# A change to a kernel

A Trainium2 kernel in raw Bass. Each change is traced through the code before it is run; then its result is given, and at the end why.

## The inputs

From the reference program:

~~~python
D_MODEL = 1024
BATCH = 1
SEQ = 512
DEPTH = 1
N_META = 16
GRID_W = 64
NA_WIN_ROWS = 8
NA_WIN_COLS = 16
NA_HEADS = 8
NA_HEAD_DIM = 64
NA_WIDTH = NA_HEADS * NA_HEAD_DIM
GLA_HEADS = 4
GLA_DK = 64
GLA_DV = 128
GLA_KW = GLA_HEADS * GLA_DK
GLA_VW = GLA_HEADS * GLA_DV
GLA_GATE_RANK = 16
GLA_GATE_TAU = 16.0
GLA_CHUNK = 64
MIX_WIDTH = NA_WIDTH + GLA_VW
IN_COLS = 3 * NA_WIDTH + 2 * GLA_KW + 2 * GLA_VW + 2 * GLA_GATE_RANK
D_FF = 2816
CONV_W = 3
RMS_EPS = 1e-6
N_HEADS = 8
HEAD_DIM = 64
ATTN_WIDTH = N_HEADS * HEAD_DIM
IDX_HEADS = 8
IDX_DIM = 64
TOPK_MAX = 256
Q_BLOCK = 128
CONV_CH = 512
CONV_WIDTH = 31
D_FF_2 = -(-8 * D_MODEL // (3 * 256)) * 256
N_MOD = 6
EPS = 1e-6
_drawn_inputs = setup_inputs
def setup_inputs(seed=0):
    out = dict(first_inputs(seed))
    for name, value in second_inputs(seed + 1).items():
        if name != "x":
            out[name + "_2"] = value
    return out
def setup_inputs(seed=0):
    import zlib
    import numpy as np
    out = dict(_drawn_inputs(seed))
    spreads = {}
    factors = {'ffn_conv_b': 3.201,
     'norm_mix_g_2': 8.0,
     'b_dw_2': 23.913,
     'conv_ln_g_2': 37.753,
     'conv_ln_b_2': 39.032,
     'norm_ffn_g_2': 8.0,
     'b_ada_2': 4.335,
     'norm_final_g_2': 7.697}
    for name, (base, spread) in spreads.items():
        noise = np.random.default_rng([zlib.crc32(name.encode()), seed]).standard_normal(out[name].shape)
        drawn = base * np.exp(spread * noise) if base else spread * noise
        out[name] = __import__('jax').numpy.asarray(drawn.astype(out[name].dtype))
    for name, factor in factors.items():
        out[name] = (out[name] * factor).astype(out[name].dtype)
    return out
~~~

## The kernel

This version passes the check below. Parts that the changes do not touch are left out, as marked.

~~~python
import numpy as np
import concourse.bass as bass
from concourse import mybir
from contextlib import ExitStack
F32 = mybir.dt.float32
F32R = mybir.dt.float32r
I32 = mybir.dt.int32
ALU = mybir.AluOpType
ACT = mybir.ActivationFunctionType
AX = mybir.AxisListType
P = 128
D = 1024
KD = D // P
# ... lines 14 to 18 left out
NA_H, DH = 8, 64
# ... lines 20 to 34 left out
ADA_EARLY = 40
VECS = [("mix_pre", 8), ("na_gain", 4), ("gate_bias", 4), ("gla_gain", 1), ("mix_post", 8),
        ("ffn_pre", 8), ("cw", 44 * CONVF), ("cb", 44), ("ffn_post", 8),
        ("mix2", 8), ("w_dw", 4 * CONV_W), ("b_dw", 4), ("ln_g", 4), ("ln_b", 4), ("ffn2", 8),
        ("b_ada", 48), ("final", 8), ("c", 8), ("eps", 1)]
# ... lines 40 to 45 left out
UNITS = [("z", 1), ("q_gl", 2), ("k_gl", 2), ("v_gl", 4), ("mixed", 16), ("w_o", 8), ("ffn_in", 2 * JF), ("ffn_out", 24),
         ("u2", 8), ("qi2", 4), ("ki2", 1), ("q2", 4), ("k2", 4), ("v2", 4),
         ("ga2", 8), ("gb2", 8), ("proj2", 8), ("out2", 8), ("ffn_in2", 2 * JF), ("ffn_out2", 24)]
# ... lines 49 to 56 left out
for _n, _w in UNITS:
    T0[_n] = _at
    _at += {"ffn_out": 8, "ffn_out2": 0, "proj2": 16, "out2": 0}.get(_n, _w)
# ... lines 60 to 94 left out
def build(nc, wstream, ada, hT, vecs, consts, masks, scanm, bias, up, out):
    ctx = ExitStack()
    with ctx:
# ... lines 98 to 113 left out
        ident = sb("ident", [P, P], at); at += 512
# ... lines 115 to 119 left out
        def v(name, k=0, n=1):
            return vec[:, VCOL[name] + k:VCOL[name] + k + n]
        csilu = small[:, 0:8]
        mod = small[:, 8:56]
# ... lines 124 to 158 left out
        GATES = o
# ... lines 160 to 172 left out
        S = sb("S", [P, 2, NCHUNK, 2, DV], arena(GATES))
# ... lines 174 to 176 left out
        rbn = sb("rbn", [P, 8, DH], arena(GATES + 23232))
# ... lines 178 to 182 left out
        FB = 90112
# ... lines 184 to 194 left out
        ada_acc = [sb(f"ada_acc{i}", [P, 1024], arena(FB + 4096 * i)) for i in range(5)]
        ada_in = [sb(f"ada_in{i}", [P, 1024], U_AT + 16384 + 4096 * i if i < 4 else arena(FB + 20480)) for i in range(ADA_RING)]
        ada_late = [sb(f"ada_late{i}", [P, 1024], arena(FB + 4096 * i)) for i in range(2)]
        ada_sum = sb("ada_sum", [P, 1024], arena(FB + 8192))
# ... lines 199 to 221 left out
        rbc = sb("rbc", [P, 8, 64], arena(45568))
# ... lines 223 to 236 left out
        G = ctx.enter_context(nc.psum_tensor("G", [P, 2, 2, 512], F32))
        B4 = ctx.enter_context(nc.psum_tensor("B4", [P, 4, 512], F32))
# ... lines 239 to 266 left out
        def _(sp):
# ... lines 268 to 290 left out
            sp.dma_start(ident[:, :], consts[:, 0:P]).then_inc(s["ident_in"], 16)
# ... lines 292 to 294 left out
            def load_ada(x):
                i = x % ADA_RING
                if x >= ADA_RING:
                    sp.wait_ge(s["ada_used"], x - ADA_RING + 1)
# ... lines 299 to 301 left out
            def load_late(k):
                if k >= 2:
                    sp.wait_ge(s["ada_used"], ADA_EARLY + k - 1)
# ... lines 305 to 333 left out
        def _(pe):
# ... lines 335 to 337 left out
            def sum_first():
                pe.wait_ge(s["act_step"], 2)
                pe.wait_ge(s["gate_low"], 1)
                for x in range(2):
                    for part in range(2):
                        last = pe.matmul(B4[:, x, 0:T // 2], ones_r[:, :], sum1[:, part, x * (T // 2):(x + 1) * (T // 2)],
                                         start=(part == 0), stop=(part == 1))
                last.then_inc(s["ss_ps"], 1)
            def sum_half(norm, half):
                r, W = NORMS[norm]
                sq, _ub, acc = scratch(norm)
# ... lines 349 to 351 left out
                pe.matmul(B4[:, half, 0:hw], ones[:, :], acc[:, cols], start=True, stop=False)
# ... lines 353 to 458 left out
            def by_token(sig, src, i, bank):
                n, t0 = (P, META + P * i) if i < 4 else (META, 0)
                for f in range(4):
                    last = pe.transpose(B4[0:n, bank, f * P:(f + 1) * P], src[:, f, t0:t0 + n], ident[:, :])
# ... lines 463 to 565 left out
            def values_by_token(hp):
                pe.wait_ge(s["evac_done"], T0["mixed"] + MIXED.index(("v", hp)) + 1)
                for i in range(4):
                    pe.transpose(B4[:, 2, i * P:(i + 1) * P], vT[:, hp % 2, META + P * i:META + P * (i + 1)], ident[:, :])
                pe.transpose(B4[0:META, 3, 0:P], vT[:, hp % 2, 0:META], ident[:, :]).then_inc(s["vna_ps"], 1)
# ... lines 571 to 584 left out
            def na_transposes(st):
# ... lines 586 to 592 left out
                    pe.wait_ge(s["meta_pt"], 1)
                for par in range(2):
                    pe.wait_ge(s["na_p"], 2 * st + par + 1)
                    for b in range(nb):
                        pe.transpose(B4[:, 2 + par, b * P:(b + 1) * P],
                                     sc[:, st % 3, par, body + b * P:body + (b + 1) * P], ident[:, :])
                    pe.transpose(B4[0:META, 2 + par, nb * P:(nb + 1) * P], sc[:, st % 3, par, meta:meta + META], ident[:, :])\
                        .then_inc(s["na_t_ps"], 1)
            def na_values(st):
                hp, a = st // 4, st % 4
                c0, W = na_window(a)
                nb = W // 16
                if a == 0 and hp >= 1:
                    pe.wait_ge(s["na_rb"], hp)
                if a == 0 and hp >= 2:
                    pe.wait_ge(s["na_div"], hp - 1)
                if st == 0:
                    pe.wait_ge(s["gln_done"], 3)
                pe.wait_ge(s["vna_done"], hp + 1)
                pe.wait_ge(s["na_pt0"], st + 1)
                pe.wait_ge(s["na_pt1"], st + 1)
                for b in range(nb + 1):
                    n, tile = (P, c0 // 16 + b) if b < nb else (META, 4)
                    for par in range(2):
                        hh = 2 * hp + par
                        last = pe.matmul(G[par * DH:(par + 1) * DH, 1, hp % 2, a * P:(a + 1) * P],
                                         vna[0:n, tile, hh * DH:(hh + 1) * DH], pt[0:n, st % 2, par, b * P:(b + 1) * P],
                                         start=(b == 0), stop=(b == nb))
                last.then_inc(s["na_o_ps"], 1)
            def na_factors(hp):
                pe.wait_ge(s["na_rinv"], hp + 1)
# ... lines 624 to 631 stand in the diff
                for f in range(4):
                    last = pe.transpose(G[:, 0, 1, f * META:(f + 1) * META], metok[:, f * P:(f + 1) * P], ident[0:META, 0:META])
                last.then_inc(s["na_turned"], 1)
            pe.wait_ge(s["gln_done"], 2)
            values_by_token(0)
            for st in range(18):
                ps = na_pieces(st)
                if st < 16:
                    na_scores(st)
                for x in ps[0:1]:
                    piece(x)
                if 1 <= st <= 16:
                    na_transposes(st - 1)
                for x in ps[1:2]:
                    piece(x)
                if 2 <= st <= 17:
                    na_values(st - 2)
                for x in ps[2:3]:
                    piece(x)
                if st in (5, 9, 13, 17):
                    na_factors((st - 5) // 4)
                if st in (5, 9, 13):
                    turned_free(st)
                    values_by_token((st - 1) // 4)
                if st == 12:
                    turned_free(st)
                    for par in range(2):
                        for hp in range(4):
                            last = pe.matmul(B4[0:META, 2 + par, hp * META:(hp + 1) * META],
                                             qna[par * DH:(par + 1) * DH, hp, 0:META],
                                             kna[par * DH:(par + 1) * DH, hp, 0:META], start=True, stop=True)
                    last.then_inc(s["meta_s_ps"], 1)
                if st == 13:
                    pe.wait_ge(s["meta_e"], 1)
                    for hh in range(NA_H):
                        last = pe.transpose(B4[0:META, 3, P + hh * META:P + (hh + 1) * META],
                                            msc[:, hh * META:(hh + 1) * META], ident[0:META, 0:META])
# ... lines 669 to 709 left out
            product(G[:, t % 2, 0:1], n % RING, [(k, k) for k in GLA_FIRST], uhi, ulo, FT0, hw).then_inc(s["tile_half"], 1)
            product(G[:, t % 2, 1:2], n % RING, [(k, k) for k in GLA_FIRST[:4]], uhi, ulo, FT0 + hw, hw, last=False)
            sum_half("mix_post", 0)
            product(G[:, t % 2, 1:2], n % RING, [(k, k) for k in GLA_FIRST[4:]], uhi, ulo, FT0 + hw, hw, first=False)\
                .then_inc(s["unit_used"], 1)
            sum_half("mix_post", 1)
            pe.wait_ge(s["vec_in"], 16)
            keep_running(9)
            def ffn_in(name, group, W):
                def block_ready(k):
                    if name == "ffn_in":
                        sum_step("ffn_pre", k)
                    split_ready(group, k)
                if name == "ffn_in":
                    two_tiles(U0[name], T0[name], block_ready, W=W)
                else:
                    two_tiles_by_steps(U0[name], T0[name], group)
                for i in range(2, 2 * JF):
                    fm_tile(U0[name] + i, T0[name] + i, 0, W)
            def ffn_out(name, before_tile):
                before = 0 if name == "ffn_out" else JF
                def part_ready(k):
                    pe.wait_ge(s["ylow_done"], before + k + 1)
                for c in range(KD - 1):
                    t = T0[name] + c
                    for x in range(3):
                        n = U0[name] + 3 * c + x
                        unit_ready(n)
                        if x == 0:
                            before_tile(t)
                        ks = range(BLK * x, min(BLK * (x + 1), JF))
# ... lines 741 to 747 stand in the diff
                        n = U0[name] + 3 * (KD - 1) + x
                        if half == 0:
                            unit_ready(n)
                            if x == 0:
# ... lines 752 to 760 stand in the diff
                            last = product(G[:, t % 2, 1:2], n % RING, blocks[4:], yhi, ylo, HW, HW, first=False, last=False)
                        else:
                            last = product(G[:, t % 2, half:half + 1], n % RING, blocks, yhi, ylo, HW * half, HW,
                                           first=(x == 0), last=(x == 2))
                        if half == 1:
                            last.then_inc(s["unit_used"], 1)
# ... lines 767 to 778 stand in the diff
            ffn_in("ffn_in", "ffn_pre", FT)
            ffn_out("ffn_out", tile_free)
            def mix2_sums(half):
                r = NORMS["mix2"][0]
                for k in range(KD):
                    if half == 0:
                        pe.wait_ge(s["sqh_done"], k + 1)
                    else:
                        pe.wait_ge(s["sq_done"], KD * r + k + 1)
                    last = pe.matmul(B4[:, half, 0:HW], ones[:, :], sqh[:, half, k, :], start=(k == 0), stop=(k == KD - 1))
                    if k == KD - 1:
                        last.then_inc(s["sq_used"], 1)
                    if half == 1 and k < 4:
                        mod_chunk(2, ada_acc[2], 4 + k)
            mix2_sums(0)
            pe.wait_ge(s["ada_used"], KD * 4)
            mix2_sums(1)
            mod_part(3, ada_acc[3])
            two_tiles_by_steps(U0["u2"], T0["u2"], "mix2")
# ... lines 798 to 804 stand in the diff
            def quarter(name, i, r):
                n, t = U0[name] + i, T0[name] + i
                if r == 0:
                    unit_ready(n)
                    tile_free(t)
                ins = product(G[:, t % 2], n % RING, [(k, k) for k in (2 * r, 2 * r + 1)], uhi, ulo, 0, SEQ,
                              first=(r == 0), last=(r == 3))
                if r == 3:
                    ins.then_inc(s["unit_used"], 1)
# ... lines 814 to 819 stand in the diff
            for i in range(2):
                fm_tile(U0["k2"] + i, T0["k2"] + i, 0, SEQ)
            def early_piece(e):
                quarter(*(("k2", 2 + e // 4) if e < 8 else ("v2", e // 4 - 2)), e % 4)
            for e in range(24):
                b, j = 1 + e // 8, e % 8
                par = j % 2
                if e == 0:
                    pe.wait_ge(s["ki_copied"], 16)
                if e < 4:
                    pe.wait_ge(s["conv31_done"], e + 1)
                else:
                    pe.wait_ge(s["idx_acc"], e - 3)
                pe.matmul(B4[:, e % 4, 0:P * (b + 1)], qi2[par * 64:(par + 1) * 64, j // 2, P * b:P * (b + 1)],
                          ki2[par * 64:(par + 1) * 64, 0:P * (b + 1)], start=True, stop=True)\
                    .then_inc(s["idx_ps"], 1)
                if par:
                    early_piece(e - 1)
                    early_piece(e)
                if e == 7:
                    pe.wait_ge(s["ln_added"], 3)
                    pe.matmul(G[:, 1, 1, :], ones[:, :], lnt[:, 0, :], start=True, stop=True).then_inc(s["ln_ps"], 1)
                if e == 15:
                    pe.wait_ge(s["wi2_done"], 1)
                    pe.wait_ge(s["ln_added"], 6)
                    pe.matmul(G[:, 0, 1, :], ones[:, :], lnt[:, 0, :], start=True, stop=True).then_inc(s["ln_ps"], 1)
            def gate_piece(x):
                quarter(*(("ga2", x // 4) if x < 32 else ("gb2", x // 4 - 8)), x % 4)
            def scores2(r):
                b, m = r // 4, r % 4
                if r >= 1:
                    pe.wait_ge(s["s2_read"], 2 * r)
                else:
                    pe.wait_ge(s["idx_acc"], 24)
                    pe.wait_ge(s["evac_done"], T0["k2"] + 4)
                for par in range(2):
                    last = pe.matmul(B4[:, par, 0:P * (b + 1)], q2[par * 64:(par + 1) * 64, m, P * b:P * (b + 1)],
                                     k2[par * 64:(par + 1) * 64, m, 0:P * (b + 1)], start=True, stop=True)
                last.then_inc(s["s2_ps"], 1)
            def transposes2(r):
                b = r // 4
                for par in range(2):
                    pe.wait_ge(s["p2_done"], 2 * r + par + 1)
                    if r >= 1:
                        pe.wait_ge(s["pt2_done"], 2 * r + par - 1)
                    for c in range(b + 1):
                        last = pe.transpose(G[:, par, 1, c * P:(c + 1) * P], S2[:, 2 * (r % 2) + par, c * P:(c + 1) * P], ident[:, :])
                    last.then_inc(s["t2_ps"], 1)
            def values2(r):
                b, m = r // 4, r % 4
                pe.wait_ge(s["pt2_done"], 2 * r + 2)
                if m == 0 and b >= 1:
                    pe.wait_ge(s["rb_done"], b)
                if m == 0 and b >= 2:
                    pe.wait_ge(s["al_done"], b - 1)
                for c in range(b + 1):
                    for par in range(2):
                        hh = 2 * m + par
                        last = pe.matmul(B4[par * 64:(par + 1) * 64, 2 + b % 2, m * P:(m + 1) * P],
                                         v2[:, c, hh * 64:(hh + 1) * 64], pt2[r % 2][:, par, c * P:(c + 1) * P],
                                         start=(c == 0), stop=(c == b))
                last.then_inc(s["o2_ps"], 1)
            def factors2(b):
                pe.wait_ge(s["rinv2"], b + 1)
# ... lines 884 to 891 stand in the diff
            scores2(0)
            pe.wait_ge(s["lnc_done"], 4)
            pe.wait_ge(s["lnv_read"], 1)
            pe.wait_ge(s["evac_done"], T0["v2"] + 4)
            for i in range(4):
                if i >= 2:
                    pe.wait_ge(s["v2_done"], i - 1)
                for f in range(4):
                    last = pe.transpose(G[:, i % 2, 1, f * P:(f + 1) * P], v2T[:, f, i * P:(i + 1) * P], ident[:, :])
                last.then_inc(s["v2_ps"], 1)
            gate_piece(3)
            pe.wait_ge(s["v2_done"], 4)
            for st in range(19):
                ps = gate_pieces(st)
                if 1 <= st < 16:
                    scores2(st)
                for x in ps[0:2]:
                    gate_piece(x)
                if 1 <= st <= 16:
                    transposes2(st - 1)
                for x in ps[2:4]:
                    gate_piece(x)
                if 2 <= st <= 17:
                    values2(st - 2)
                if st >= 5 and st % 4 == 1:
                    factors2(st // 4 - 1)
                for x in ps[4:]:
                    gate_piece(x)
            for i in range(8):
                n, hi, lo = U0["proj2"] + i, (ch, ah)[i % 2], (cl, al)[i % 2]
                unit_ready(n)
                if i == 0:
                    pe.wait_ge(s["cl_done"], 4)
                    pe.wait_ge(s["evac_done"], T0["proj2"])
                    pe.wait_ge(s["pt2_done"], 32)
                if i == 1:
                    pe.wait_ge(s["al_done"], 4)
                for ct in range(2):
                    t = T0["proj2"] + 2 * i + ct
                    pe.wait_ge(s["evac_done"], t - 3)
                    last = product(G[:, t % 2, (t // 2) % 2:(t // 2) % 2 + 1], n % RING, [(4 * ct + k, k) for k in range(4)],
                                   hi, lo, 0, SEQ)
                last.then_inc(s["unit_used"], 1)
            pe.wait_ge(s["evac_done"], T0["out2"])
            two_tiles(U0["out2"], T0["out2"], lambda k: pe.wait_ge(s["ml_done"], k + 1), mh, ml, W=SEQ)
            for i in range(2, 8):
                n, t = U0["out2"] + i, T0["out2"] + i
                unit_ready(n)
                residual_free("out2", i)
                if i < 7:
                    product(G[:, t % 2], n % RING, [(k, k) for k in range(KD)], mh, ml, 0, SEQ).then_inc(s["unit_used"], 1)
                else:
                    product(G[:, t % 2, 0:1], n % RING, [(k, k) for k in range(KD)], mh, ml, 0, HW).then_inc(s["tile_half"], 1)
                    product(G[:, t % 2, 1:2], n % RING, [(k, k) for k in range(4)], mh, ml, HW, HW, last=False)
                    sum_half("ffn2", 0)
                    product(G[:, t % 2, 1:2], n % RING, [(k, k) for k in range(4, KD)], mh, ml, HW, HW, first=False)\
# ... lines 948 to 954 stand in the diff
            rounded = [0]
            def hi_through(n):
                while rounded[0] <= min(n, NUNIT - 1):
                    m = rounded[0]
                    act.wait_ge(s[f"unit_in{m % RING}"], 16 * (m // RING) + 16)
                    act.activation(whi[:, m % RING, :], raw[:, m % RING, :], ACT.Copy).then_inc(s["unit_hi"], 1)
                    rounded[0] += 1
            def ln_and_exp():
                nc.scalar.preload_act_table_set("natural_log_exp_and_others")
            def square(norm, k, src):
                r, W = NORMS[norm]
                depth = square_depth(norm)
                if k >= depth:
                    if norm in ADDED:
                        act.wait_ge(s["sq_added"], added_before(norm) + k + 1 - depth)
                    else:
                        act.wait_ge(s["sq_used"], KD * unadded(norm) + k - 1)
                act.activation(scratch(norm)[0][:, k % depth, 0:W], src, ACT.Square).then_inc(s["sq_done"], 1)
            def root(norm):
                r, W = NORMS[norm]
                nh, hw = norm_halves(W)
                rstd = scratch(norm)[2]
                if norm in ADDED:
                    act.wait_ge(s["ss_ps"], ADDED.index(norm) + 1)
                else:
                    act.wait_ge(s["sq_used"], KD * (unadded(norm) + 1))
                act.activation(rstd[:, 0:W].rearrange("p (x w) -> p x w", x=nh), B4[:, 0:nh, 0:hw], ACT.Ln,
                               bias=v("eps"), scale=1.0 / D).then_inc(s["ln_done"], 1)
                act.wait_ge(s["ln_done"], r + 1)
                act.activation(rstd[:, 0:W], rstd[:, 0:W], ACT.Exp, scale=-0.5).then_inc(s["rstd_done"], 1)
            def square_half(norm, half, src):
# ... lines 986 to 1006 left out
            def high_step(norm, i):
                k, c0, w = STEPS[i]
                shift = mod[:, k:k + 1] if norm == "mix2" else mod[:, 24 + k:25 + k]
# ... lines 1010 to 1267 left out
            for half in range(2):
# ... lines 1269 to 1276 left out
                if half == 0:
                    act.wait_ge(s["modv_done"], 1)
# ... lines 1279 to 1282 left out
                if half == 0:
                    act.wait_ge(s["ada_used"], ADA_EARLY)
# ... lines 1285 to 1296 left out
            act.wait_ge(s["modv_done"], 1)
# ... lines 1298 to 1448 left out
            residual_tiles("ffn_out2", 3, "final")
        @block.vector
        def _(dve):
            step = [0]
            def link(ins):
                step[0] += 1
                ins.then_inc(s["dve_step"], 1)
                dve.wait_ge(s["dve_step"], step[0])
# ... lines 1457 to 1468 left out
            def low_step(norm, i):
                k, c0, w = STEPS[i]
                shift = mod[:, k:k + 1] if norm == "mix2" else mod[:, 24 + k:25 + k]
                dve.wait_ge(s["uhi_done"], SPLITS[norm] + i + 1)
                dve.scalar_tensor_tensor(ulo[:, k, c0:c0 + w], normed_bank(i)[:, 0:w], shift,
                                         uhi[:, k, c0:c0 + w].bitcast(F32), ALU.add, ALU.subtract).then_inc(s["ulo_done"], 1)
# ... lines 1475 to 1481 left out
            def add_square(norm, k):
                r, W = NORMS[norm]
                sq, _ub, acc = scratch(norm)
# ... lines 1485 to 1489 left out
                dve.tensor_tensor(acc[:, 0:W], sq[:, 0, 0:W] if k == 1 else acc[:, 0:W], sq[:, k % depth, 0:W], ALU.add)\
# ... lines 1491 to 1524 left out
            def gate_in(j):
                b = j % 2
                dve.wait_ge(s["gate_ps"], j + 1)
                dve.tensor_scalar(tx[:, j, :].rearrange("p (x w) -> p x w", x=2), B4[:, 2 * b:2 * b + 2, 0:T // 2],
                                  v("gate_bias", j), None, ALU.add).then_inc(s["gate_x"], 1)
            def gate_scan(j):
# ... lines 1531 to 1536 left out
                dve.tensor_tensor_scan(kend[:, j, flip], scan_keep[:, j // 2, flip], tx[:, j, flip], 0.0,
                                       ALU.mult, ALU.add).then_inc(s["gate_b"], 1)
# ... lines 1539 to 1605 left out
            link(dve.memset(S[:, 1, NCHUNK - 1, :, :], 0.0))
            for i in range(NCHUNK - 1):
                for d, c in ((0, i), (1, NCHUNK - 1 - i)):
# ... lines 1609 to 1612 left out
                    for hp in range(2):
                        dve.scalar_tensor_tensor(S[:, d, to, hp, :], S[:, d, c, hp, :], dec[:, 2 * d + hp, c:c + 1],
                                                 B4[:, 2 * (i % 2) + d, hp * DV:(hp + 1) * DV], ALU.mult, ALU.add)\
# ... lines 1616 to 1618 left out
            link(dve.memset(Amat[:, :, :], 0.0))
            for i in range(5):
# ... lines 1621 to 1624 left out
                for par in range(2):
                    for d in range(2):
                        if d == 1:
                            link(last)
# ... lines 1629 to 1636 left out
            def gla_output(hh):
                dve.wait_ge(s["grs_done"], 1)
                dve.wait_ge(s["sg_done"], 1)
                link(dve.scalar_tensor_tensor(oT[:, hh, :], oT[:, hh, :], v("gla_gain"), grs[:, hh, :],
                                              ALU.mult, ALU.mult))
                dve.tensor_tensor(oT[:, hh, :], oT[:, hh, :], sg[:, hh, :], ALU.mult).then_inc(s["ogl_out"], 1)
            def na_soft(st):
# ... lines 1644 to 1652 left out
                dve.scalar_tensor_tensor(sc[:, b, :, 0:N], B4[:, 0:2, 0:N], DH ** -0.5, biasn[:, hp % 2, :, first:first + N],
                                         ALU.mult, ALU.add).then_inc(s["na_s"], 1)
                dve.wait_ge(s["na_s"], st + 1)
                dve.tensor_reduce(nmx[:, 2 * b:2 * b + 2], sc[:, b, :, 0:N], AX.X, ALU.max, negate=True)\
# ... lines 1657 to 1663 left out
            def na_inverse(hp):
                dve.wait_ge(s["na_p"], 8 * (hp + 1))
                link(dve.reciprocal(rinv, row_sum[:, hp % 2, :]))
                if hp >= 1:
                    dve.wait_ge(s["na_r_ps"], hp)
                dve.tensor_copy(rbn[:, :, :], rinv.unsqueeze(2).broadcast_to([P, 8, DH])).then_inc(s["na_rinv"], 1)
# ... lines 1670 to 1675 left out
            def na_add(hp):
# ... lines 1677 to 1680 left out
                dve.tensor_tensor(a, sqn[:, 0, META:T] if hp == 1 else a, sqn[:, hp % 2, META:T], ALU.add).then_inc(s["na_acc"], 1)
# ... lines 1682 to 1685 left out
            for st in range(18):
# ... lines 1687 to 1693 left out
                if st == 13:
# ... lines 1695 to 1699 left out
                    link(dve.tensor_reduce(mx[0:META], ms, AX.X, ALU.max))
# ... lines 1701 to 1712 left out
                if st == 15:
                    link(dve.tensor_reduce(mx[0:META].rearrange("p (b a) -> p a b", a=2),
                                           ms.rearrange("p (a b) k -> p a b k", a=2), AX.X, ALU.add))
                    link(dve.reciprocal(mx[0:META], mx[0:META]))
# ... lines 1717 to 1727 left out
            dve.tensor_reduce(accn[:, 0:META], sqm[:, :, :].rearrange("p f n -> p n f"), AX.X, ALU.add).then_inc(s["na_acc"], 1)
# ... lines 1729 to 1745 left out
            for k in range(KD + 2):
# ... lines 1747 to 1751 left out
                if 1 <= k <= KD:
                    q = k - 1
                    dve.wait_ge(s["normed"], q + 1)
                    dve.tensor_tensor(h[:, q, FT0:T], h[:, q, FT0:T], ub2[:, q % 2, 0:FT], ALU.add).then_inc(s["h_done"], 1)
# ... lines 1756 to 1770 left out
            link(dve.memset(ag[:, :, FT:FT + 1], 0.0))
            def conv3(p, half):
# ... lines 1773 to 1779 left out
                dve.tensor_scalar(dst, taps[0], w(0), v("cb", half + 2 * p), ALU.mult, ALU.add).then_inc(s["conv_step"], 1)
                dve.wait_ge(s["conv_step"], 4 * p + (2 * half + 1))
                dve.scalar_tensor_tensor(dst, taps[1], w(1), dst, ALU.mult, ALU.add)\
                   .then_inc(s["conv_step"], 1)
                dve.wait_ge(s["conv_step"], 4 * p + (2 * half + 2))
                dve.scalar_tensor_tensor(dst, taps[2], w(2), dst, ALU.mult, ALU.add)\
                   .then_inc(s["conv_done"], 1)
            def gated(p, before):
                x = p % 3
                y, value = (B4[:, p % 2, :], B4[:, p % 2, :]) if before == 0 else (yf[:, x, :], tv[:, x, :])
                dve.tensor_tensor(y, value, tg[:, x, :], ALU.mult).then_inc(s["yf_done"], 1)
                dve.wait_ge(s["yhi_done"], p + (before + 1))
                dve.tensor_tensor(ylo[:, p, :], y, yhi[:, p, :].bitcast(F32), ALU.subtract)\
                   .then_inc(s["ylow_done"], 1)
            for p in range(JF):
                take(p, 0)
                conv3(p, 0)
                take(p, 1)
                conv3(p, 1)
                dve.wait_ge(s["gelu_done"], p + 1)
                gated(p, 0)
            dve.wait_ge(s["ylow_done"], JF)
            dve.wait_ge(s["csilu"], 1)
            def ada_step(x, block, acc):
                k = x % KD
                part = B4[:, 0:2, :].rearrange("p a b -> p (a b)") if x < ADA_EARLY else acc[:, :]
                if x:
                    dve.wait_ge(s["ada_used"], x)
                if k == 0:
                    ins = dve.tensor_scalar(part, block[:, :], csilu[:, k:k + 1], None, ALU.mult)
                else:
# ... lines 1811 to 1816 stand in the diff
                    part = x // KD
                    dve.wait_ge(s[f"ada_in{x % ADA_RING}"], 16 * (x // ADA_RING) + 16)
                    ada_step(x, ada_in[x % ADA_RING], ada_acc[part])
# ... lines 1820 to 1827 stand in the diff
            for half in range(2):
                cols, hcols = slice(HW * half, HW * half + HW), slice(META + HW * half, META + HW * half + HW)
                if half == 0:
                    dve.wait_ge(s["half_step"], HALF_SQUARED["ffn_post"] + 2)
                    factor, added = B4[:, 2, 0:HW], s["h_half"]
                else:
                    dve.wait_ge(s["rstd_done"], NORMS["ffn_post"][0] + 1)
                    dve.wait_ge(s["h_half"], KD)
                    factor, added = G[:, t % 2, 0, 0:HW], s["h_done"]
                for k in range(KD + 1):
                    if k < KD:
                        if k >= 2:
                            dve.wait_ge(added, KD * half + k - 1)
                        dve.scalar_tensor_tensor(G[:, 1 - t % 2, k % 2, 0:HW], m2[:, k, cols], v("ffn_post", k), factor,
                                                 ALU.mult, ALU.mult).then_inc(s["normed"], 1)
                    if k >= 1:
                        q = k - 1
                        dve.wait_ge(s["normed"], KD * (half + 1) + q + 1)
                        dve.tensor_tensor(h[:, q, hcols], h[:, q, hcols], G[:, 1 - t % 2, q % 2, 0:HW], ALU.add)\
                           .then_inc(added, 1)
            normalise("mix2", 0)
            link(dve.memset(z2[:, :, 0:CONV_W - 1], 0.0))
            def gated_u(j):
                dve.wait_ge(s["evac_done"], T0["u2"] + 2 * j + 2)
                x = z2[:, j, CONV_W - 1:CONV_W - 1 + SEQ]
                dve.tensor_tensor(x, x, sgm[:, j % 2, :], ALU.mult).then_inc(s["z_done"], 1)
                dve.wait_ge(s["z_done"], j + 1)
            order = conv_order()
            taps = [op for op in order if op[1] < CONV_W - 1]
# ... lines 1857 to 1864 stand in the diff
                    dve.tensor_scalar(B4[:, j, :], z, w, v("b_dw", j), ALU.mult, ALU.add).then_inc(s["tap_done"], 1)
                    continue
                dve.wait_ge(s["tap_done"], taps.index((j, k - 1)) + 1)
                if k < CONV_W - 1:
                    dve.scalar_tensor_tensor(B4[:, j, :], z, w, B4[:, j, :], ALU.mult, ALU.add).then_inc(s["tap_done"], 1)
                else:
                    dve.scalar_tensor_tensor(cacc[:, j, :], z, w, B4[:, j, :], ALU.mult, ALU.add)\
                       .then_inc(s["conv31_done"], 1)
            def scx(b):
                first = (0, 0, 256, 640)[b]
                return scb[:, first:first + P * (b + 1)]
            def index_score(e):
                b, j = 1 + e // 8, e % 8
                dve.wait_ge(s["relu_done"], e + 1)
                r = B4[:, e % 4, 0:P * (b + 1)]
                w = wi2[:, b, j:j + 1]
                if j == 0:
                    ins = dve.tensor_scalar(scx(b), r, w, None, ALU.mult)
                else:
                    dve.wait_ge(s["idx_acc"], e)
                    ins = dve.scalar_tensor_tensor(scx(b), r, w, scx(b), ALU.mult, ALU.add)
                ins.then_inc(s["idx_acc"], 1)
            def select(b, part):
                x = scx(b)
                if part == 0:
                    dve.wait_ge(s["idx_acc"], 8 * b)
                    diag = x[:, P * b:P * (b + 1)]
                    link(dve.tensor_tensor(diag, diag, caus[:, :], ALU.add))
                link(dve.max(top8, x))
                link(dve.match_replace(x, top8, x, TAKEN))
                if part == 15:
                    link(dve.tensor_scalar(x, x, TAKEN / 2, -1e30, ALU.is_gt, ALU.mult))
# ... lines 1897 to 1899 left out
            def add_groups(src, first):
                dve.tensor_tensor(lnt[:, 0, :], src[:, 0, :], src[:, 1, :], ALU.add).then_inc(s["ln_added"], 1)
                for c in (2, 3):
                    dve.wait_ge(s["ln_added"], first + c - 1)
                    dve.tensor_tensor(lnt[:, 0, :], lnt[:, 0, :], src[:, c, :], ALU.add).then_inc(s["ln_added"], 1)
# ... lines 1905 to 1910 left out
            for j in range(4):
                dve.scalar_tensor_tensor(cacc[:, j, :], G[:, 1, 1, :], -1.0 / CONV_CH, cacc[:, j, :], ALU.mult, ALU.add)\
# ... lines 1913 to 1928 left out
            def soft2(r):
# ... lines 1930 to 1934 left out
                link(dve.scalar_tensor_tensor(ps, ps, 64 ** -0.5, mask, ALU.mult, ALU.add))
                if r >= 2:
                    dve.wait_ge(s["t2_ps"], 2 * r - 2)
                for par in range(2):
                    dve.scalar_tensor_tensor(x[:, par, :], dtab[:, 384 - P * b:384 - P * b + W], 2.0 ** -(2 * m + par + 1), ps[:, par, :],
                                             ALU.mult, ALU.add).then_inc(s["s2_read"], 1)
                dve.wait_ge(s["s2_read"], 2 * r + 2)
                dve.tensor_reduce(nmx[:, 2 * (r % 2):2 * (r % 2) + 2], x, AX.X, ALU.max, negate=True).then_inc(s["nmx2"], 1)
            for st in range(19):
# ... lines 1944 to 1948 left out
                if st >= 4 and st % 4 == 0:
# ... lines 1950 to 1953 left out
                    link(dve.reciprocal(rinv, row_sum[:, b % 2, :]))
                    dve.tensor_copy(rbc[:, :, :], rinv.unsqueeze(2).broadcast_to([P, 8, 64])).then_inc(s["rinv2"], 1)
# ... lines 1956 to 1967 left out
            for i in range(4):
                dve.wait_ge(s["evac_done"], T0["proj2"] + 4 * (i + 1))
                dve.wait_ge(s["sgb_done"], i // 2 + 1)
                for ct in range(2):
                    c = 2 * i + ct
                    dve.tensor_tensor(yab[:, ct, :], yab[:, ct, :], sgb[c // 4][:, c % 4, :], ALU.mult)
                    link(dve.tensor_tensor(yab[:, 2 + ct, :], yab[:, 2 + ct, :], sga[:, c, :], ALU.mult))
                    dve.tensor_tensor(yab[:, ct, :], yab[:, ct, :], yab[:, 2 + ct, :], ALU.add).then_inc(s["mrg_done"], 1)
# ... lines 1976 to 1990 left out
            def add_residual(name, per, scale, norm):
                before = KD * (2 if name == "out2" else 3)
                for c in range(KD - 1):
                    dve.wait_ge(s["unit_used"], U0[name] + per * (c + 1))
                    dve.scalar_tensor_tensor(h[:, c, META:T], G[:, (T0[name] + c) % 2, 0, :], scale(c), h[:, c, META:T],
                                             ALU.mult, ALU.add).then_inc(s["h_done"], 1)
                    if c >= 2:
                        add_square(norm, c - 1)
                add_square(norm, KD - 2)
                c, t = KD - 1, T0[name] + KD - 1
                for half in range(2):
                    cols = slice(META + HW * half, META + HW * half + HW)
                    if half == 0:
                        dve.wait_ge(s["tile_half"], HALVED.index(norm) + 1)
                    else:
                        if norm == "ffn2":
                            norm_step(norm, 0)
                        dve.wait_ge(s["unit_used"], U0[name] + per * KD)
                    dve.scalar_tensor_tensor(h[:, c, cols], G[:, t % 2, half, 0:HW], scale(c), h[:, c, cols],
                                             ALU.mult, ALU.add).then_inc(s["h_half" if half == 0 else "h_done"], 1)
                    if half == 0 and norm == "final":
                        dve.wait_ge(s["h_done"], before + KD - 1)
                        finish(0)
                dve.wait_ge(s["h_done"], before + KD)
            dve.wait_ge(s["modv_done"], 2)
            add_residual("out2", 1, lambda c: mod[:, 16 + c:17 + c], "ffn2")
            normalise("ffn2", 1)
            for p in range(JF):
                dve.wait_ge(s["evac_done"], T0["ffn_in2"] + 2 * p + 2)
                gated(p, JF)
                if 4 <= p <= 18 and p % 2 == 0:
# ... lines 2022 to 2029 stand in the diff
def _columns(w, cols):
    cols = list(cols)
    units = []
    for i in range(0, len(cols), P):
        c = cols[i:i + P]
        u = np.zeros((P, KD, P), np.float32)
        u[:, :, :len(c)] = w[:, c].reshape(KD, P, len(c)).transpose(1, 0, 2)
        units.append(u.reshape(P, KD * P))
    return units
def _deep(w):
    units = []
    for c in range(KD):
        b = np.zeros((24, P, P), np.float32)
        b[:JF] = w[:, c * P:(c + 1) * P].reshape(JF, P, P)
        units += list(b.reshape(3, BLK, P, P).transpose(0, 2, 1, 3).reshape(3, P, BLK * P))
    return units
def _shallow(w, i):
    return w[:, 256 * i:256 * (i + 1)].reshape(4, P, 2, P).transpose(1, 2, 0, 3).reshape(P, BLK * P)
def layout(x):
    f = {k: np.asarray(a) for k, a in x.items()}
    w1, w2 = f["w_in"][0], f["w_in_2"][0]
    o = np.cumsum([0, 512, 512, 512, 256, 256, 512, 512, 32])
    r = lambda a, n=None: range(o[a], o[a + 1])
    stream = _columns(w1, list(r(7)) * 4) + _columns(w1, r(3)) + _columns(w1, r(4)) + _columns(w1, r(5))
    part = {"q": 0, "k": 1, "v": 2, "g": 6}
    for kind, i in MIXED:
        stream += _columns(w1, r(part[kind])[P * i:P * (i + 1)])
    stream += _columns(f["w_o"][0], range(D))
    ffn = [c for j in range(JF) for half in (0, DFF) for c in range(half + P * j, half + P * (j + 1))]
    stream += _columns(f["w_ffn_in"][0], ffn) + _deep(f["w_ffn_out"][0])
    q2, k2, v2, qi, ki, wi, u2, ga, gb = np.cumsum([0, 512, 512, 512, 512, 64, 8, 1024, 1024])
# ... lines 2061 to 2073 left out
    vecs = {"mix_pre": f["norm_mix_pre"], "na_gain": f["na_out_gain"],
# ... lines 2075 to 2078 left out
            "ln_b": f["conv_ln_b_2"], "ffn2": f["norm_ffn_g_2"], "b_ada": f["b_ada_2"],
# ... lines 2080 to 2085 left out
    ident = np.eye(P, dtype=np.float32)
# ... lines 2087 to 2089 left out
    consts = np.ascontiguousarray(np.concatenate([ident, onesm, causal, dist], 1))
# ... lines 2091 to 2128 left out
~~~

## The check

Each version is built for the chip and then run in the instruction-level simulator with its race detector on. The run must end, and the outputs must be finite and agree with the reference within bounds. A version can fail by a data race, a semaphore race, a deadlock, NaN or inf, wrong values, a read of memory that it has not written, or a refusal by the build. The simulator fills memory that was never written with NaN and refuses most reads of bytes that still belong to an earlier tile.

## Change 1, to the kernel above

~~~diff
--- before.py
+++ after.py
@@ -624,8 +624,8 @@
                 if hp >= 1:
                     pe.wait_ge(s["na_div"], hp)
                 for a in range(4):
-                    last = pe.matmul(G[:, 1, (hp + 1) % 2, a * P:(a + 1) * P], rbn[:, 2 * a:2 * a + 2, :], ident[:, :],
-                                     start=True, stop=True)
+                    last = pe.transpose(G[:, 1, (hp + 1) % 2, a * P:(a + 1) * P],
+                                        rbn[:, 2 * a:2 * a + 2, :].rearrange("p a d -> p (a d)"), ident[:, :])
                 last.then_inc(s["na_r_ps"], 1)
             def meta_turn():
                 pe.wait_ge(s["na_o_scaled"], 1)
@@ -741,7 +741,7 @@
                         product(G[:, t % 2], n % RING, [(k - BLK * x, k) for k in ks], yhi, ylo, 0, SEQ,
                                 first=(x == 0), last=(x == 2), ready=(lambda i: part_ready(BLK * x + i)) if c == 0 else None).then_inc(s["unit_used"], 1)
                     if name == "ffn_out" and c in (3, 5):
-                        mod_part((c - 3) // 2, ada_acc[(c - 3) // 2])
+                        mod_turned((c - 3) // 2, ada_acc[(c - 3) // 2], B4[:, 2:4, :])
                 t, norm = T0[name] + KD - 1, "ffn_post" if name == "ffn_out" else "final"
                 for half in range(2):
                     for x in range(3):
@@ -752,9 +752,12 @@
                                 before_tile(t)
                         blocks = [(k - BLK * x, k) for k in range(BLK * x, min(BLK * (x + 1), JF))]
                         if half == 1 and x == 0:
+                            if name == "ffn_out2":
+                                pe.wait_ge(s["mod_read"], 4)
                             product(G[:, t % 2, 1:2], n % RING, blocks[:4], yhi, ylo, HW, HW, last=False)
                             if name == "ffn_out":
                                 pe.wait_ge(s["ada_used"], KD * 3)
+                                pe.wait_ge(s["mod_read"], 2)
                                 for k in range(4):
                                     mod_chunk(2, ada_acc[2], k)
                             sum_half(norm, 0)
@@ -767,12 +770,19 @@
                     if half == 0:
                         last.then_inc(s["tile_half"], 1)
                 sum_half(norm, 1)
+            def mod_turned(part, acc, banks):
+                pe.wait_ge(s["ada_used"], KD * (part + 1))
+                if part == 1:
+                    pe.wait_ge(s["mod_read"], 1)
+                for k in range(KD):
+                    last = pe.transpose(banks[:, k // 4, (k % 4) * P:(k % 4 + 1) * P], acc[:, k * P:(k + 1) * P], ident[:, :])
+                last.then_inc(s["mod_ps"], 1)
             def mod_part(part, acc):
                 pe.wait_ge(s["ada_used"], KD * (part + 1))
                 for k in range(KD):
                     mod_chunk(part, acc, k)
             def mod_chunk(part, acc, k):
-                last = pe.matmul(B4[:, 2 if part < 2 else 3, KD * part + k:KD * part + k + 1],
+                last = pe.matmul(B4[:, 3, KD * part + k:KD * part + k + 1],
                                  acc[:, k * P:(k + 1) * P], ones[:, 0:1], start=True, stop=True)
                 if k == KD - 1:
                     last.then_inc(s["mod_ps"], 1)
@@ -798,7 +808,7 @@
             for i in range(2, 8):
                 fm_tile(U0["u2"] + i, T0["u2"] + i, 0, SEQ)
                 if i == 3:
-                    mod_part(4, ada_acc[4])
+                    mod_turned(4, ada_acc[4], G[:, :, 1, :])
             for i in range(4):
                 fm_tile(U0["qi2"] + i, T0["qi2"] + i, 0, SEQ)
             fm_tile(U0["ki2"], T0["ki2"], 0, SEQ)
@@ -814,6 +824,7 @@
             for i in range(4):
                 fm_tile(U0["q2"] + i, T0["q2"] + i, 0, SEQ)
                 if i == 1:
+                    pe.wait_ge(s["mod_read"], 3)
                     for f in range(4):
                         last = pe.transpose(G[:, 0, 1, 8 * f:8 * f + 8], wi2T[64:72, f * P:(f + 1) * P], ident[64:72, 64:72])
                     last.then_inc(s["wi2_ps"], 1)
@@ -884,8 +895,8 @@
                 if b >= 1:
                     pe.wait_ge(s["al_done"], b)
                 for m in range(4):
-                    last = pe.matmul(B4[:, 2 + (b + 1) % 2, m * P:(m + 1) * P],
-                                     rbc[:, 2 * m:2 * m + 2, :], ident[:, :], start=True, stop=True)
+                    last = pe.transpose(B4[:, 2 + (b + 1) % 2, m * P:(m + 1) * P],
+                                        rbc[:, 2 * m:2 * m + 2, :].rearrange("p a d -> p (a d)"), ident[:, :])
                 last.then_inc(s["r2_ps"], 1)
             for x in range(3):
                 gate_piece(x)
@@ -948,7 +959,7 @@
                         .then_inc(s["unit_used"], 1)
             sum_half("ffn2", 1)
             ffn_in("ffn_in2", "ffn2", SEQ)
-            mod_part(5, ada_sum)
+            mod_turned(5, ada_sum, G[:, :, 1, :])
             ffn_out("ffn_out2", lambda t: residual_free("ffn_out2", t - T0["ffn_out2"]))
         @block.scalar
         def _(act):
@@ -1811,6 +1822,12 @@
                     ins = dve.scalar_tensor_tensor(part if k < KD - 1 else acc[:, :], block[:, :], csilu[:, k:k + 1], part,
                                                    ALU.mult, ALU.add)
                 ins.then_inc(s["ada_used"], 1)
+            def mod_sums(part, banks):
+                dve.wait_ge(s["mod_ps"], part + 1)
+                for x in range(2):
+                    last = dve.tensor_reduce(mod[:, KD * part + 4 * x:KD * part + 4 * x + 4],
+                                             banks[:, x, :].rearrange("p (k m) -> p k m", k=4), AX.X, ALU.add)
+                last.then_inc(s["mod_read"], 1)
             x = 0
             for k in range(1, KD):
                 while x < ada_by(3 * k + 5):
@@ -1820,8 +1837,10 @@
                     x += 1
                 if k < KD - 1:
                     add_square("ffn_post", k)
-            dve.wait_ge(s["mod_ps"], 2)
-            link(dve.tensor_tensor(mod[:, 0:16], B4[:, 2, 0:16], v("b_ada", 0, 16), ALU.add))
+                if k in (4, 6):
+                    mod_sums(k // 2 - 2, B4[:, 2:4, :])
+            dve.wait_ge(s["mod_read"], 2)
+            link(dve.tensor_tensor(mod[:, 0:16], mod[:, 0:16], v("b_ada", 0, 16), ALU.add))
             dve.scalar_tensor_tensor(gm2, mod[:, 8:16], 1.0, v("mix2", 0, 8), ALU.add, ALU.mult).then_inc(s["modv_done"], 1)
             dve.wait_ge(s["modv_done"], 1)
             t = T0["ffn_out"] + KD - 1
@@ -1857,8 +1876,10 @@
             for j, k in order:
                 z, w = z2[:, j, k:k + SEQ], v("w_dw", 4 * k + j)
                 if (j, k) == (2, 0):
-                    dve.wait_ge(s["mod_ps"], 5)
-                    link(dve.tensor_tensor(mod[:, 16:40], B4[:, 3, 16:40], v("b_ada", 16, 24), ALU.add))
+                    mod_sums(4, G[:, :, 1, :])
+                    dve.tensor_tensor(mod[:, 16:32], B4[:, 3, 16:32], v("b_ada", 16, 16), ALU.add)
+                    dve.wait_ge(s["mod_read"], 3)
+                    link(dve.tensor_tensor(mod[:, 32:40], mod[:, 32:40], v("b_ada", 32, 8), ALU.add))
                     dve.scalar_tensor_tensor(gf2, mod[:, 32:40], 1.0, v("ffn2", 0, 8), ALU.add, ALU.mult).then_inc(s["modv_done"], 1)
                 if k == 0:
                     gated_u(j)
@@ -2022,8 +2043,9 @@
                     k = p // 2 - 2
                     dve.wait_ge(s[f"ada_late{k % 2}"], 16 * (k // 2) + 16)
                     ada_step(ADA_EARLY + k, ada_late[k % 2], ada_sum)
-            dve.wait_ge(s["mod_ps"], 6)
-            dve.tensor_tensor(mod[:, 40:48], B4[:, 3, 40:48], v("b_ada", 40, 8), ALU.add).then_inc(s["modv_done"], 1)
+            mod_sums(5, G[:, :, 1, :])
+            dve.wait_ge(s["mod_read"], 4)
+            dve.tensor_tensor(mod[:, 40:48], mod[:, 40:48], v("b_ada", 40, 8), ALU.add).then_inc(s["modv_done"], 1)
             dve.wait_ge(s["modv_done"], 3)
             add_residual("ffn_out2", 3, lambda c: mod[:, 40 + c:41 + c], "final")
             finish(1)
~~~

### Trace

1. Hunks in order.
   - `na_factors`: identity matmul becomes `pe.transpose` of `rbn` into `G[:, 1, (hp+1)%2]`.
   - `ffn_out`, c = 3 and 5: `mod_turned` on `ada_acc[0]`, `ada_acc[1]` into `B4[:, 2:4, :]`.
   - Last tile: PE waits `mod_read` 4 (ffn_out2) and 2 (ffn_out).
   - New `mod_turned`; `mod_chunk` always uses B4 bank 3.
   - u2, i = 3: part 4 goes to `G[:, :, 1, :]`.
   - q2, i = 1: PE waits `mod_read` 3.
   - `factors2`: transpose of `rbc` into B4 bank 2 + (b+1)%2.
   - After ffn_in2: part 5 goes to `G[:, :, 1, :]`.
   - DVE: new `mod_sums`, called after k = 4, after k = 6, at conv step (2, 0), and after the last `gated`; the bias adds of columns 0:16, 32:40 and 40:48 become in place.

2. `na_factors` and `factors2`. The old matmul gave `rbn.T @ ident`; a transpose gives `in.T @ identity`, the same 128×128 block. `rbn[:, 2*a:2*a+2, :]` is 2×64 contiguous columns, so `p (a d)` is [128, 128]. `ident` is F32 by the same `sb` form, and G and B4 are F32, so a transpose's output keeps the input dtype. Banks, waits and the `na_r_ps` / `r2_ps` increments are unchanged. No difference.

3. Arithmetic of `mod_turned` plus `mod_sums`. The old chunk k gave sum over p of `acc[p, 128k+m]` at partition m. The transpose puts `acc[p, 128k+m]` at partition m, bank k//4, column (k%4)·128+p. `mod_sums` views bank x as [P, 4, 128] and reduces X into `mod[:, 8*part+4x : +4]`. For k = 5: bank 1, block 1, column 8·part+5. For k = 7: bank 1, block 3, column 8·part+7. The mapping agrees. Each transpose is 128 columns and stays in one bank; VectorE may read PSUM, and the F32 output of four per partition has the same form as the existing `nmx` reduce.

4. Could parts 0 and 1 deadlock? PE after c = 3 waits `ada_used` 8, as before. DVE at k = 4 runs its ada steps, then `add_square("ffn_post", 4)`, then `mod_sums(0)` waiting `mod_ps` 1. The square of tile 4 comes from a product that PE issues after `mod_turned(0)`, so `mod_ps` 1 needs nothing further from DVE. After c = 5, PE waits `ada_used` 16 and `mod_read` 1; the latter comes from DVE at k = 4, which needs nothing that PE issues after tile 5. The former is the wait `mod_part(1)` already had, and DVE's new stop at k = 4 releases before it. At k = 6, DVE waits `mod_ps` 2, issued by PE before tile 6. At tile 7, PE waits `ada_used` 24 and `mod_read` 2; `mod_read` 2 comes at k = 6, with no wait on the half-1 product. No cycle appears.

5. Who else holds B4 banks 2 and 3 at c = 3? Ada accumulation sits in `B4[:, 0:2, :]`. The `gated(p, 0)` stage uses banks p%2, and whatever conv or gelu used is over: PE at c = 0 waited `ylow_done` up to JF, and DVE waited `gelu_done` before each `gated`. The ffn_post sums use `B4[:, half]`, banks 0 and 1. The factor `B4[:, 2, 0:HW]` is read by DVE after `half_step`; ACT's half 0 code contains `act.wait_ge(s["modv_done"], 1)`, though the exact writing line is left out. `modv_done` 1 follows `dve.wait_ge(s["mod_read"], 2)`, so both reduces are finished by then.

6. PE against DVE in those banks. The Trainium skill's PSUM page says that different engines on one bank and quadrant at once raise a collision. Part 0's write ends with `mod_ps` 1, then DVE reads, then `mod_read` 1 admits part 1. Part 1's read ends with `mod_read` 2, and PE waits for that before `mod_chunk(2, ada_acc[2], k)` writes bank 3. The increment sits on the second reduce only; VectorE's queue is strict FIFO, so the earlier reduce starts first. Completion is the question: the increment fires when the second reduce completes, and the queue is strict FIFO, so the first one's accesses lie behind it. The first reduce's small SBUF write is consumed only after `mod_read` 2, a wait on that later instruction. Closed.

7. Parts 2 and 3. `mod_chunk` writes bank 3 columns 16–23 and 24–31; `mod_ps` reaches 3 and 4 on k = 7. These are start/stop single matmuls over stale transposed data: `start=True` overwrites. The read is `B4[:, 3, 16:32]` after `mod_sums(4)` has waited `mod_ps` 5. PE completes matmuls in order, so 5 covers 3 and 4. Columns 32–39 no longer come from B4.

8. Part 4: is `G[:, :, 1, :]` free at u2 i = 3? SEQ is 512, and `add_residual` reads a whole SEQ tile from `G[:, .., 0, :]`, while gate quarters run beside `transposes2` in `G[:, par, 1]`; so the SEQ tiles of `fm_tile` and `quarter` use half 0 only. Before the mix2 norm steps, the last users of half 1 are ffn_post's last tile and the `normed` scratch `G[:, 1 - t%2, k%2]`, both before the last of the mix2 squares. `normed_bank` is left out; even if it lies there, its readers produce `uhi` and `ulo`, which PE needs for tiles 0 and 1 before reaching i = 3. No overlap remains.

9. After part 4. qi2, ki2 and q2 tiles 0 and 1 write half 0. The wi2 transposes write `G[:, 0, 1]` only after `mod_read` 3. LN's `G[:, 1, 1]` at e = 7 comes later on PE and inherits that wait. Could `mod_read` 3 be starved? DVE reaches (2, 0) through gated u2 tiles and taps; `mod_ps` 5 was issued at u2 i = 3, and nothing printed in that path waits on `wi2_ps`. `conv_order` is left out, but its ops wait on `evac_done` for u2 and on `tap_done`. No cycle. Bank 3's read before conv j = 3 keeps its old place.

10. In-place adds. `mod[:, 0:16]` is read after `mod_read` 2, `mod[:, 32:40]` after 3, `mod[:, 40:48]` after 4; each wait covers the reduces that wrote it. The vector skill page warns that DRAIN alone does not make a same-engine read-after-write safe, and these waits supply the semaphore. The unlinked add to `mod[:, 16:32]` is followed by a linked op and by `gf2`'s increment of `modv_done` before consumers of columns 16–31.

11. Part 5. PE waits `ada_used` 48, fed at p = 4, 6, …, 18: eight steps from 40. `G[:, :, 1, :]` was last used by out2's final half and possibly the ffn2 steps, all behind the u operands of ffn_in2. ffn_out2 tiles 0–6 and the first half of tile 7 write half 0. Tile 7's half 1 waits `mod_read` 4, which DVE raises before `add_residual`, needing only `mod_ps` 6. No cycle, no overlap.

12. Counters. `mod_ps` rises 1 to 6 from PE alone, `mod_read` 1 to 4 from DVE alone in the order of parts 0, 1, 4, 5, matching every threshold. How `s` is filled is left out, so whether the name `mod_read` exists cannot be read here.

13. Weighing. No fault is found in values, banks, order or waits. The riskiest new access is PE's bank 3 write by `mod_chunk(2, …)` after DVE's reduce of the same bank, closed by `pe.wait_ge(s["mod_read"], 2)`. The residual doubt is in unseen bank users and the semaphore table. The forecast is a pass.

Verdict before the run: it passes the check (chance of passing: 86 in 100).

### Result

The version passed the check. It also gave the right result on a Trainium2 chip.

## Why change 1 passed

A near version failed with a data race:

~~~text
PsumBankConflict: PSUM bank conflict (core 0): DVE READ(B4) and the earlier PE WRITE(B4) both use PSUM bank 7, partitions 0-31, and nothing orders them: the earlier instruction is PE instruction #4875 and engine DVE is only synchronized with PE instructions through #4794.
Prior Instruction I-6578 :  PE Matmult out=[dt.float32@B4_set+1554:[[2048, 128], [1, 1]]] in=[dt.float32@ones_57_set:[[128, 128], [1, 1]], dt.float32@ada_acc2_119_set+256:[[1024, 128], [1, 128]]] start_tensor_calc=True stop_tensor_calc=True tile_size=(128, 128) tile_position=(0, 0) 
[cut]
~~~

From that version to this one:

~~~diff
--- before.py
+++ after.py
@@ -758,4 +758,5 @@
                             if name == "ffn_out":
                                 pe.wait_ge(s["ada_used"], KD * 3)
+                                pe.wait_ge(s["mod_read"], 2)
                                 for k in range(4):
                                     mod_chunk(2, ada_acc[2], k)
@@ -1824,6 +1825,8 @@
             def mod_sums(part, banks):
                 dve.wait_ge(s["mod_ps"], part + 1)
-                dve.tensor_reduce(mod[:, KD * part:KD * part + KD].rearrange("p (x k) -> p x k", x=2),
-                                  banks.rearrange("p x (k m) -> p x k m", k=4), AX.X, ALU.add).then_inc(s["mod_read"], 1)
+                for x in range(2):
+                    last = dve.tensor_reduce(mod[:, KD * part + 4 * x:KD * part + 4 * x + 4],
+                                             banks[:, x, :].rearrange("p (k m) -> p k m", k=4), AX.X, ALU.add)
+                last.then_inc(s["mod_read"], 1)
             x = 0
             for k in range(1, KD):
@@ -1835,7 +1838,6 @@
                 if k < KD - 1:
                     add_square("ffn_post", k)
-                if k == 4:
-                    mod_sums(0, B4[:, 2:4, :])
-            mod_sums(1, B4[:, 2:4, :])
+                if k in (4, 6):
+                    mod_sums(k // 2 - 2, B4[:, 2:4, :])
             dve.wait_ge(s["mod_read"], 2)
             link(dve.tensor_tensor(mod[:, 0:16], mod[:, 0:16], v("b_ada", 0, 16), ALU.add))
~~~

The weakest place is PSUM bank 3 of `B4` (bank 7 in the message, if `G` takes the first four). PE's `mod_turned(1, …)` fills `B4[:, 2:4, :]`, DVE reduces both banks, and PE then puts `mod_chunk(2, ada_acc[2], k)` into bank 3. Here `pe.wait_ge(s["mod_read"], 2)` stands before those chunks, and `mod_read` reaches 2 only with DVE's second reduce of part 1. So the read ends before the write starts. DVE can get there without the half-1 product that PE holds back: `mod_sums` for part 1 runs after the k = 6 square and waits for `mod_ps` 2, which PE raises after c = 5.

The near version lacked that wait and ran `mod_sums(1, …)` after the k loop. Its message names a DVE read of B4 against a PE matmul with `ada_acc2` and `ones` into bank 7, column 1554 − 1536 = 18, which is chunk k = 2 of part 2; DVE was synchronized with PE only through #4794, before #4875. The DVE instruction itself is cut from the message; among the printed lines, the reduce of part 1 is the DVE read of that bank which fits. The wait orders that reduce before the chunk.

The rule, from the message and the PSUM skill page: two engines on one bank and quadrant must be ordered, whatever columns they use. The near version also used one reduce across two banks; its message does not concern that.

The trace in hindsight. Step 6 decided it: it names the reduce of part 1 against `mod_chunk(2, …)` in bank 3 and closes it with the wait on `mod_read` 2. Step 4 supports it by showing that DVE reaches that increment without the half-1 product.

Step 5 rested in part on the left-out writer of the half-0 factor; step 8 on the left-out `normed_bank`; step 9 on the left-out `conv_order`; step 12 on the left-out semaphore table. The pass settles step 12's doubt about the name `mod_read`, and the race detector found no conflict from the unseen bank users in that run. The chip run gave the right result too, though one run does not prove every timing.

To carry over. When a sum moves from PE to a DVE reduce over whole PSUM banks, list every later PE write into those banks, in other columns too, and find what orders it behind the reduce, such as a wait on the increment of that reduce or of a later DVE compute instruction.
